# A change to a kernel

A Trainium2 kernel in raw Bass. Each change is traced through the code before it is run; then its result is given, and at the end why.

## The inputs

From the reference program:

~~~python
D_MODEL = 1024
BATCH = 1
SEQ = 256
DEPTH = 2
N_MIXERS = 2
SB_HEADS = 16
SB_HEAD_DIM = D_MODEL // SB_HEADS
SB_BLOCK = 128
RET_HEADS = 4
RET_QK_DIM = D_MODEL // RET_HEADS
RET_V_DIM = 2 * D_MODEL // RET_HEADS
RET_CHUNK = 128
ROPE_BASE = 10000.0
MLP_HIDDEN = 4 * D_MODEL
RMS_EPS = 1e-6
GN_EPS = 1e-6
N_SB_LAYERS = (DEPTH + N_MIXERS - 1) // N_MIXERS
N_RET_LAYERS = DEPTH // N_MIXERS
F32 = jnp.float32
DEPTH_2 = 1
N_META = 16
BLOCK = 128
PAD = BLOCK - N_META
EPS = 1e-6
NEG_INF = -1e30
H_A = 8
DK_A = 128
DV_A = 128
CONV_K = 4
CHUNK = 64
H_B = 8
DH_B = 128
FORGET_BIAS = 2.0
N_KEYS = 128
N_EXPERTS = N_KEYS * N_KEYS
H_P = 8
D_QP = 256
TOPK = 16
PEER_BLOCK = 256
A_QK = H_A * DK_A
A_V = H_A * DV_A
B_W = H_B * DH_B
BRANCH_W = A_V
CONV_CH = 2 * A_QK + A_V
IN_SIZES = (CONV_CH, A_V, H_A, H_A, 3 * B_W, H_B, 2 * D_MODEL)
IN_COLS = 2 * A_QK + 2 * A_V + 2 * H_A + 3 * B_W + H_B + 2 * D_MODEL
_drawn_inputs = setup_inputs
def setup_inputs(seed=0):
    out = dict(first_inputs(seed))
    for name, value in second_inputs(seed + 1).items():
        if name != "x":
            out[name + "_2"] = value
    return out
def setup_inputs(seed=0):
    import zlib
    import numpy as np
    out = dict(_drawn_inputs(seed))
    spreads = {}
    factors = {'norm_mix_2': 4.606,
     'o_norm_a_2': 8.0,
     'q_norm_b_2': 8.0,
     'k_norm_b_2': 8.0,
     'f_bias_2': 4.861,
     'norm_ffn_2': 8.0,
     'peer_wq_2': 4.04,
     'peer_sub_keys_2': 3.98,
     'expert_u_2': 4.446,
     'expert_v_2': 4.003}
    for name, (base, spread) in spreads.items():
        noise = np.random.default_rng([zlib.crc32(name.encode()), seed]).standard_normal(out[name].shape)
        drawn = base * np.exp(spread * noise) if base else spread * noise
        out[name] = jnp.asarray(drawn.astype(out[name].dtype))
    for name, factor in factors.items():
        out[name] = (out[name] * factor).astype(out[name].dtype)
    return out
~~~

## The kernel

This version passes the check below. Parts that the changes do not touch are left out, as marked.

~~~python
from contextlib import ExitStack
import numpy as np
import concourse.bass as bass
from concourse import mybir
F32 = mybir.dt.float32
F32R = mybir.dt.float32r
I32 = mybir.dt.int32
U32 = mybir.dt.uint32
ALU = mybir.AluOpType
ACT = mybir.ActivationFunctionType
AX = mybir.AxisListType.X
P = 128
D = 1024
KD = D // P
S = 256
NT = S // P
META = 16
SM = META + S
# ... lines 19 to 21 left out
H2, DH = 8, 128
HG = 4
CONV_K = 4
CONV_CH = 3 * H2 * DH
KEYS, TOPK, PEER_H = 128, 16, 8
EPS = 1e-6
BANK = 512
# ... lines 29 to 35 stand in the diff
LN_EXP = "natural_log_exp_and_others"
TILES = [(0, META), (META, P), (META + P, P)]
FIRST_BLOCK = ("sb_keep", "sb_cap", "cos", "sin", "decay", "g_final")
PEER_ONLY = ("g_peer", "keys")
def cols_blocks(w):
    k, n = w.shape
    return w.reshape(KD, P, n // COLS_W, COLS_W).transpose(2, 1, 0, 3).reshape(-1, P, BLK)
def rows_blocks(w):
    k, n = w.shape
    w = w.reshape(k // (ROWS_K * P), ROWS_K, P, n // BANK, BANK)
# ... lines 46 to 48 left out
def weight_stream(a):
    w_in = a["w_in_2"][0]
    at = np.cumsum([0, CONV_CH, D, H2, H2, CONV_CH, H2, 2 * D])
# ... lines 52 to 66 left out
    where, at = {}, 0
# ... lines 68 to 77 left out
    before = (p < f)
# ... lines 79 to 99 left out
def vectors(a):
# ... lines 101 to 110 left out
    rows = {"g_final": a["g_final"], "g_peer": a["norm_ffn_2"][0]}
# ... lines 112 to 114 left out
class Signal:
    def __init__(self, nc, name):
        self.sem, self.start, self.total = nc.alloc_semaphore(name), {}, 0
# ... lines 118 to 120 left out
    def at(self, stage, k):
        return self.start[stage] + k
class Steps:
    def __init__(self, nc, name):
        self.sem, self.n = nc.alloc_semaphore(name), 0
    def of(self, ins):
        ins.then_inc(self.sem, 1)
        self.n += 1
        return ins
class Dense:
    def __init__(self, name, first, n):
        self.name, self.first, self.n = name, first, n
# ... lines 133 to 142 left out
class Program:
    def __init__(self, nc, ins, out, where):
        self.nc, self.ins, self.out, self.where = nc, ins, out, where
        self.pe, self.dve, self.act, self.pool, self.sp = nc.tensor, nc.vector, nc.scalar, nc.gpsimd, nc.sync
        self.memory()
        self.signals()
    def place(self, name, shape, dt=F32):
        n = 4 * int(np.prod(shape[1:]))
        t = self.nc.alloc_sbuf_tensor_at(name, shape, dt, offset=self.top)
        self.top += (n + 31) // 32 * 32
        self.most = max(self.most, self.top)
        return t
    def place_constants(self, group):
        t = self.place("sb_" + group, [P, self.ins["constants_" + group].shape[1]])
        for name, (rows, at, n) in self.where[group].items():
            self.C[name] = t[0:rows, at:at + n]
        return t
    def memory(self):
        nc = self.nc
# ... lines 162 to 177 stand in the diff
        stage = self.top
        self.normed = {}
        for name, n in NORMS:
            if name not in ("final", "peer"):
                self.top = stage
                self.normed[name] = self.place("normed_" + name, [P, n, D])
        self.top = stage
        self.sb_qk = self.place("sb_qk", [P, 16, S])
        self.sb_v = self.place("sb_v", [P, NT, D])
# ... lines 187 to 191 left out
        self.top = stage
# ... lines 193 to 195 left out
        self.top = stage
# ... lines 197 to 203 left out
        self.top = keep
        self.ret_o = [self.place("ret_" + n, [P, 2 * KD, S], F32R) for n in ("hi", "lo")]
        self.top = late
# ... lines 207 to 216 left out
        self.top = delta
# ... lines 218 to 231 left out
        self.top = mixer
        self.z = self.place("zT", [P, H2, S])
        self.z_sq = self.place("zs", [P, H2, S])
        self.top = mixer
        self.fa_qkv = self.place("fa_qkv", [P, 3 * H2, SM])
        self.fa_v = self.place("fa_v", [P, 3, H2 * P])
        self.fa_sq = self.place("fa_sq", [P, 2, H2, SM])
        self.fa_x = [self.place(f"fa_x{b}", [P, SM]) for b in range(4)]
        self.fa_p = [self.place(f"fa_p{b}", [P, 3, P]) for b in range(2)]
        self.fa_stat = self.place("fa_stat", [P, 16, 4])
        self.top = mixer
# ... lines 243 to 274 stand in the diff
        s = lambda name: Signal(nc, name)
        self.x_landed = nc.alloc_semaphore("x_landed")
        self.always_landed = nc.alloc_semaphore("always_landed")
        self.first_landed = nc.alloc_semaphore("first_landed")
        self.meta_landed = nc.alloc_semaphore("meta_landed")
        self.peer_landed = nc.alloc_semaphore("peer_landed")
        self.stored = nc.alloc_semaphore("stored")
        self.block_full = [nc.alloc_semaphore(f"block_full{i}") for i in range(SLOTS)]
        self.hi_made = nc.alloc_semaphore("block_hi_made")
        self.lo_made = nc.alloc_semaphore("block_lo_made")
        self.blocks_read = nc.alloc_semaphore("blocks_read")
        self.power_set = nc.alloc_semaphore("power_set")
        self.v_step, self.a_step, self.g_step = (Steps(nc, n + "_step") for n in ("vector", "scalar", "gpsimd"))
        self.st, at = {}, 0
# ... lines 289 to 291 left out
        self.freed_v, self.freed_a = s("cols_banks_freed_by_vector"), s("cols_banks_freed_by_scalar")
# ... lines 293 to 318 left out
        self.sb_scaled = nc.alloc_semaphore("sb_q_scaled")
        (self.sb_logits, self.sb_copied, self.sb_neg, self.sb_exp, self.sb_log, self.sb_soft, self.sb_kept, self.sb_sums,
         self.sb_diff, self.sb_capped, self.sb_weights, self.sb_values, self.sb_out_hi, self.sb_out_lo) = (
            nc.alloc_semaphore("sb_" + n) for n in (
                "logits", "copied", "neg_abs", "exp_made", "log_made", "softplus", "kept", "sums", "diff", "capped",
                "weights_made", "values", "out_hi", "out_lo"))
        (self.ret_rot_q, self.ret_rot_k, self.ret_silu, self.ret_scores, self.ret_decayed, self.ret_values, self.ret_var,
         self.ret_root, self.ret_gated) = (nc.alloc_semaphore("ret_" + n) for n in (
            "q_rotated", "k_rotated", "silu", "scores", "decayed", "values", "variance", "root", "gated"))
        (self.small_hi_made, self.small_lo_made, self.small_done, self.lam_exp_b, self.lam_exp_a, self.lam_y, self.lam_soft,
         self.lam_cum, self.lam_eg, self.lam_tail, self.lam_ready, self.tok_turned, self.tok_ready) = (
            nc.alloc_semaphore(n) for n in (
                "small_hi", "small_lo", "small_rows", "lam_exp_b", "lam_exp_a", "lam_y", "lam_soft", "lam_cum", "lam_eg",
                "lam_tail", "lam_ready", "tok_turned", "tok_ready"))
        self.conv_silu = nc.alloc_semaphore("conv_silu")
        self.conv_moved = nc.alloc_semaphore("conv_padded")
# ... lines 335 to 341 left out
        names = {"rows": 3, "rows_used": 3, "gam": 3, "prod": 3, "prod_used": 3, "turn": 3, "turn_used": 3, "masked": 3, "attn": 2,
                 "back": 3, "A": 3, "eye": 3, "T0": 2, "T0_pool": 1, "B": 15, "M": 15, "M1": 15, "Z": 15, "T": 15, "ks": 2,
                 "rhs": 2, "pv": 3, "vn": 3, "sp": 3, "po": 2, "state": 3, "out": 2}
# ... lines 345 to 348 left out
        self.z_gated = nc.alloc_semaphore("z_gated")
        (self.fa_turned, self.fa_moved, self.fa_gain, self.fa_scores, self.fa_shift, self.fa_max, self.fa_exp, self.fa_probs,
         self.fa_back, self.fa_pT, self.fa_values, self.fa_out) = (nc.alloc_semaphore("fa_" + n) for n in (
            "v_turned", "v_moved", "gain", "scores", "shifted", "max", "exp_made", "probs", "probs_turned", "probs_moved",
            "values", "out"))
        self.branch_hi = nc.alloc_semaphore("branch_hi_made")
        self.branch_lo = nc.alloc_semaphore("branch_lo_made")
# ... lines 356 to 364 stand in the diff
    def bank(self, b, width=BANK):
        return self.psum[:, b * BANK:b * BANK + width]
    def banks(self, first, n, width=BANK):
        return self.psum[:, first * BANK:(first + n) * BANK].rearrange("p (b n) -> p b n", b=n)[:, :, 0:width]
    def sync_blocks(self):
        w = self.ins["weights"]
        for b in range(N_BLOCKS):
            if b >= SLOTS:
                self.sp.wait_ge(self.lo_made, PARTS * (b - SLOTS + 1))
            self.sp.dma_start(self.raw[b % SLOTS][:, :], w[b]).then_inc(self.block_full[b % SLOTS], 16)
    def scalar_split(self, b):
        if b >= N_BLOCKS:
            return
        n = BLK // PARTS
        self.act.wait_ge(self.block_full[b % SLOTS], 16 * (b // SLOTS + 1))
        if b >= SLOTS:
            self.act.wait_ge(self.blocks_read, b - SLOTS + 1)
        for p in range(PARTS):
            f = slice(p * n, (p + 1) * n)
            self.act.activation(self.w_hi[b % SLOTS][:, f], self.raw[b % SLOTS][:, f], ACT.Copy).then_inc(self.hi_made, 1)
    def vector_split(self, b):
        if b >= N_BLOCKS:
            return
        n = BLK // PARTS
        for p in range(PARTS):
            f = slice(p * n, (p + 1) * n)
            self.dve.wait_ge(self.hi_made, PARTS * b + p + 1)
            self.dve.tensor_tensor(self.w_lo[b % SLOTS][:, f], self.raw[b % SLOTS][:, f], self.w_hi[b % SLOTS][:, f],
                                   ALU.subtract).then_inc(self.lo_made, 1)
    def product(self, out, w, x, first, last):
        (wh, wl), (xh, xl) = w, x
        self.pe.matmul(out, wh, xh, start=first, stop=False)
        self.pe.matmul(out, wh, xl, start=False, stop=False)
        return self.pe.matmul(out, wl, xh, start=False, stop=last)
    def tensor_cols(self, name, x, width, by_vector, by_scalar):
        pe, st = self.pe, self.st[name]
        xh, xl = x
        for s in range(st.n):
            b = st.first + s
            pe.wait_ge(self.lo_made, PARTS * (b + 1))
            if s >= 4 and by_vector:
                pe.wait_ge(self.freed_v.sem, self.freed_v.at(name, s - 3))
            if s >= 4 and by_scalar:
                pe.wait_ge(self.freed_a.sem, self.freed_a.at(name, s - 3))
            w = [y[b % SLOTS][:, :].rearrange("p (k n) -> p k n", k=KD) for y in (self.w_hi, self.w_lo)]
            for sub in range(2):
                f = slice(sub * P, (sub + 1) * P)
                for k in range(KD):
                    mm = self.product(self.bank(2 * (s % 4) + sub, width), [y[:, k, f] for y in w],
                                      (xh[:, k, 0:width], xl[:, k, 0:width]), k == 0, k == KD - 1)
            mm.then_inc(self.blocks_read, 1)
# ... lines 416 to 418 left out
        pe, st, halves = self.pe, self.st[name], HALVES[name]
# ... lines 420 to 436 left out
        st = self.st[name]
# ... lines 438 to 440 left out
        st, halves = self.st[name], HALVES[name]
# ... lines 442 to 454 left out
    def scalar_put(self, name, dst, width):
        st = self.st[name]
        for s in range(st.n):
            self.act.wait_ge(self.blocks_read, st.first + s + 1)
            self.scalar_split(st.first + s + SLOTS)
            self.act.activation(dst[:, 2 * s + 1, :], self.cols_bank(s, width)[:, 1, :], ACT.Copy).then_inc(self.freed_a.sem, 1)
    def vector_put(self, name, dst, width):
        st = self.st[name]
        for s in range(st.n):
            self.dve.wait_ge(self.blocks_read, st.first + s + 1)
            self.vector_split(st.first + s + SLOTS)
            self.dve.tensor_copy(dst[:, 2 * s, :], self.cols_bank(s, width)[:, 0, :]).then_inc(self.freed_v.sem, 1)
# ... lines 467 to 476 left out
    def scalar_squares(self, name):
        for j, (ap, n, _) in enumerate(self.norm_tiles(name)):
            if j % 2 == 1:
                self.act.activation(self.psum[0:n, j * D:(j + 1) * D], ap, ACT.Square,
                                    accum_out=self.stat[0:n, j:j + 1]).then_inc(self.squared_a.sem, 1)
# ... lines 482 to 681 left out
        st = self.st[up]
# ... lines 683 to 696 left out
        st = self.st[up]
# ... lines 698 to 706 left out
    def tensor_retention(self):
# ... lines 708 to 719 left out
        def scores(hd):
            b = self.bank(hd % 2)
            if hd >= 2:
                pe.wait_ge(self.ret_decayed, hd - 1)
            for key, (q0, o) in enumerate(((0, 0), (P, S))):
                for k in range(2):
                    mm = pe.matmul(b[:, o:o + S - q0], rot[:, 8 + 2 * hd + k, key * P:key * P + P],
                                   rot[:, 2 * hd + k, q0:S], start=(k == 0), stop=(k == 1))
            mm.then_inc(self.ret_scores, 1)
# ... lines 729 to 765 left out
        for half, op in ((0, ALU.subtract), (1, ALU.add)):
# ... lines 767 to 835 left out
            dve.wait_ge(self.rooted.sem, self.rooted.at("final", t + 1))
# ... lines 837 to 848 left out
    def scalar_small(self):
        act, C, row = self.act, self.C, self.row
# ... lines 851 to 856 left out
        for i in range(2):
            if i:
                act.wait_ge(self.lam_cum, 1)
                act.activation(row("eG"), row("G"), ACT.Exp).then_inc(self.lam_eg, 1)
                for c, n in TILES:
                    act.activation(row("tail")[:, c:c + n], row("G")[:, c:c + n], ACT.Exp, scale=-1.0,
                                   bias=row("G")[:, c + n - 1:c + n]).then_inc(self.lam_tail, 1)
# ... lines 864 to 867 left out
    def vector_small(self):
        dve, C, row, step = self.dve, self.C, self.row, self.v_step
        def then(ins):
            step.of(ins)
            dve.wait_ge(step.sem, step.n)
# ... lines 873 to 901 left out
    def tensor_token_columns(self):
        pe, ps = self.pe, self.bank(3)
# ... lines 904 to 910 left out
    def vector_token_columns(self):
        dve, ps, w = self.dve, self.bank(3), 4 * H2
# ... lines 913 to 929 left out
    def vector_row_sums(self, name, n, width, total, eps):
        for j in range(n):
            rows, sums = self.lam[:, 9 - j, 0:width], self.bank(7 - j, width)[0:H2, :]
            self.dve.wait_ge(self.rms_sums.sem, self.rms_sums.at(name, j + 1))
            self.dve.tensor_scalar(rows, sums, 1.0 / total, eps, ALU.mult, ALU.add).then_inc(self.rms_read.sem, 1)
    def scalar_row_roots(self, name, n, width):
        act = self.act
        for j in range(n):
            rows = self.lam[:, 9 - j, 0:width]
# ... lines 939 to 942 left out
    def tensor_row_scale(self, name, n, width):
        pe = self.pe
        for j in range(n):
            rows = self.lam[:, 9 - j, 0:width]
# ... lines 947 to 965 left out
        st = self.st["conv"]
# ... lines 967 to 973 left out
    def tensor_cols_after(self, name, x, width, s0, after):
        pe, st = self.pe, self.st[name]
        xh, xl = x
# ... lines 977 to 991 left out
        act, pad, st = self.act, CONV_K - 1, self.st["conv"]
# ... lines 993 to 1010 left out
    def vector_conv(self):
        dve, pad, st, step = self.dve, CONV_K - 1, self.st["conv"], self.v_step
        w = self.C["conv"].rearrange("p (c k) -> p c k", k=CONV_K)
        for s in range(st.n):
# ... lines 1015 to 1017 left out
            for tap in range(CONV_K):
                for sub in range(2):
# ... lines 1020 to 1023 left out
                    else:
                        dve.wait_ge(step.sem, value[sub])
                        ins = dve.scalar_tensor_tensor(out, x, wt, out, ALU.mult, ALU.add)
# ... lines 1027 to 1035 left out
    def of(self, name, t):
        x = self.d_meta[name][:, :] if t == 0 else self.d_wide[name][:, t - 1, :]
        return x.rearrange("p (h n) -> p h n", h=HG)
    def each(self, constant, n, at=0):
# ... lines 1040 to 1042 left out
    LEVELS = (4, 7, 7)
# ... lines 1044 to 1046 left out
        return sum(len(self.active(l)) for l in range(1, lvl)) + self.active(lvl).index(t) + 1
    def tensor_delta(self, group):
        pe, C, d = self.pe, self.C, self.d
# ... lines 1050 to 1058 left out
            mm.then_inc(d["rows"].sem, 1)
# ... lines 1060 to 1073 left out
                pe.transpose(kt[:, hh * P:(hh + 1) * P], k[:, hh, tile], C["ident"][:, :])
                mm = pe.transpose(vt[:, hh * P:(hh + 1) * P], v[:, hh, tile], C["ident"][:, :])
# ... lines 1076 to 1083 left out
        for lvl in range(1, 7):
            for t in self.active(lvl):
                n, i = TILES[t][1], self.level_count(lvl, t)
                b, tt = self.of("dB", t), self.of("dTT", t)
                ps = self.bank([6, 0, 3][t])[0:n, :]
# ... lines 1089 to 1108 left out
        for t, (c, n) in enumerate(TILES):
# ... lines 1110 to 1125 left out
            ps = self.bank(2)
            for hh in range(HG):
                mm = pe.matmul(ps[:, H[hh]], self.d_ktail[0:n, t, H[hh]], self.d_vn[0:n, H[hh]], start=True, stop=True)
            mm.then_inc(d["sp"].sem, 1)
# ... lines 1130 to 1164 left out
    def vector_delta(self, group):
        dve, d, step = self.dve, self.d, self.v_step
# ... lines 1167 to 1170 left out
        for j, name in enumerate(("beta", "eG", "G")):
            first = HG * (j % 2)
            rows = self.banks(first, HG, SM)
# ... lines 1174 to 1189 left out
        for t, (c, n) in enumerate(TILES):
# ... lines 1191 to 1195 left out
            first = dve.tensor_tensor(at, kk[:, 0:HG * n].rearrange("p (h n) -> p h n", h=HG), self.d_gam[0:n, :, tile], ALU.mult)
# ... lines 1197 to 1225 left out
        for lvl in range(1, 7):
            for t in self.active(lvl):
                n, i, final = TILES[t][1], self.level_count(lvl, t), lvl == self.LEVELS[t] - 1
# ... lines 1229 to 1240 left out
        for t, (c, n) in enumerate(TILES):
# ... lines 1242 to 1250 left out
            ps = self.bank(2)
# ... lines 1252 to 1266 left out
        pool, d, step = self.pool, self.d, self.g_step
# ... lines 1268 to 1295 left out
        act, st = self.act, self.st["delta_z"]
# ... lines 1297 to 1304 left out
        dve, st = self.dve, self.st["delta_z"]
# ... lines 1306 to 1316 left out
    UNITS = [(h, t) for h in range(H2) for t in range(NT)]
    def tensor_forgetting(self):
        pe, C = self.pe, self.C
        q, k, v = self.fa_parts()
        st = self.st["fa_qkv"]
# ... lines 1322 to 1330 left out
        for t, (c, n) in enumerate(TILES):
            for half in range(2):
                ps = self.bank(j)[0:n, :]
# ... lines 1334 to 1338 left out
        for i in range(len(self.UNITS) + 3):
            u = i
            if u < len(self.UNITS):
                h, t = self.UNITS[u]
                w = META + P * (t + 1)
                ps = self.bank(u % 4, w)
# ... lines 1345 to 1349 left out
            if 0 <= u < len(self.UNITS):
                h, t = self.UNITS[u]
                ps, x = self.bank(4 + u % 2), self.fa_x[u % 4]
# ... lines 1353 to 1370 left out
    def scalar_forgetting(self):
# ... lines 1372 to 1385 left out
        for i in range(len(self.UNITS) + 2):
            u = i - 2
            if 0 <= u < len(self.UNITS):
                h, t = self.UNITS[u]
                ps, p = self.bank(4 + u % 2), self.fa_p[u % 2]
# ... lines 1391 to 1402 left out
        dve, C, step = self.dve, self.C, self.v_step
# ... lines 1404 to 1447 left out
    def scalar_merge(self):
        act, gates, y = self.act, self.gates, self.y
        act.wait_ge(self.fa_out, len(self.UNITS))
        for o, pair in zip((self.oaT, self.obT), self.branch):
            act.activation(pair[0][:, :, :], o[:, :, :], ACT.Copy).then_inc(self.branch_hi, 1)
        st = self.st["gates"]
        for s in range(st.n):
            act.wait_ge(self.blocks_read, st.first + s + 1)
            self.scalar_split(st.first + s + SLOTS)
            act.activation(gates[:, 2 * s + 1, :], self.cols_bank(s, S)[:, 1, :], ACT.Sigmoid).then_inc(self.freed_a.sem, 1)
            act.wait_ge(self.freed_v.sem, self.freed_v.at("gates", s + 1))
            act.activation(gates[:, 2 * s, :], gates[:, 2 * s, :], ACT.Sigmoid).then_inc(self.cols_done_a.sem, 1)
        for name in ("branch_a", "branch_b"):
            st = self.st[name]
            for s in range(st.n):
                at = slice(KD * (name == "branch_b") + 2 * s, KD * (name == "branch_b") + 2 * s + 2)
                act.wait_ge(self.blocks_read, st.first + s + 1)
                self.scalar_split(st.first + s + SLOTS)
                act.activation(y[:, at, :], self.cols_bank(s, S), ACT.Copy).then_inc(self.freed_a.sem, 1)
                if name == "branch_b":
                    act.wait_ge(self.merged, s + 1)
                    act.activation(self.branch[0][0][:, 2 * s:2 * s + 2, :], y[:, 2 * s:2 * s + 2, :], ACT.Copy).then_inc(self.merged_hi, 1)
        self.scalar_rows("mix_out")
    def vector_merge(self):
        dve, gates, y, step = self.dve, self.gates, self.y, self.v_step
# ... lines 1473 to 1475 left out
        st = self.st["gates"]
        for s in range(st.n):
            dve.wait_ge(self.blocks_read, st.first + s + 1)
            self.vector_split(st.first + s + SLOTS)
            dve.tensor_copy(gates[:, 2 * s, :], self.cols_bank(s, S)[:, 0, :]).then_inc(self.freed_v.sem, 1)
        dve.wait_ge(self.cols_done_a.sem, self.cols_done_a.at("gates", 8))
        st = self.st["branch_a"]
        for s in range(st.n):
            at = slice(2 * s, 2 * s + 2)
            self.vector_split(st.first + s + SLOTS)
            dve.wait_ge(self.freed_a.sem, self.freed_a.at("branch_a", s + 1))
            dve.tensor_tensor(y[:, at, :], y[:, at, :], gates[:, at, :], ALU.mult).then_inc(self.cols_done_v.sem, 1)
        dve.wait_ge(self.cols_done_v.sem, self.cols_done_v.at("branch_a", 4))
        st = self.st["branch_b"]
        for s in range(st.n):
            at, at_b = slice(2 * s, 2 * s + 2), slice(KD + 2 * s, KD + 2 * s + 2)
            self.vector_split(st.first + s + SLOTS)
            dve.wait_ge(self.freed_a.sem, self.freed_a.at("branch_b", s + 1))
            step.of(dve.tensor_tensor(y[:, at_b, :], y[:, at_b, :], gates[:, at_b, :], ALU.mult))
            dve.wait_ge(step.sem, step.n)
            dve.tensor_tensor(y[:, at, :], y[:, at, :], y[:, at_b, :], ALU.add).then_inc(self.merged, 1)
            dve.wait_ge(self.merged_hi, s + 1)
            dve.tensor_tensor(self.branch[0][1][:, at, :], y[:, at, :], self.branch[0][0][:, at, :],
# ... lines 1499 to 1564 stand in the diff
            dve.wait_ge(self.rooted.sem, self.rooted.at("peer", t + 1))
# ... lines 1566 to 1587 stand in the diff
        def then(ins):
            step.of(ins)
            dve.wait_ge(step.sem, step.n)
        def top16(values, rest, val, idx):
            then(dve.max(val[:, 0:8], values))
            step.of(dve.max_index(idx[:, 0:8], val[:, 0:8], values))
# ... lines 1594 to 1609 stand in the diff
        for j in range(2):
            then(dve.tensor_tensor(self.hot[:, j], self.C["iota"][:, None, :].to_broadcast([P, TOPK, TOPK]),
# ... lines 1612 to 1665 stand in the diff
        self.tensor_stick()
        self.tensor_mlp(0)
        self.tensor_retention()
        self.tensor_mlp(1)
        self.tensor_norm("mixer")
        self.tensor_small()
        self.tensor_conv()
# ... lines 1673 to 1680 left out
    def scalar_program(self):
        act = self.act
        act.dma_start(self.h[:, :, :], self.ins["x"].rearrange("o (t p) d -> p (o t) d", p=P)).then_inc(self.x_landed, 16)
        act.dma_start(self.t_always[:, :], self.ins["constants_always"]).then_inc(self.always_landed, 16)
        act.dma_start(self.t_first[:, :], self.ins["constants_first"]).then_inc(self.first_landed, 16)
        act.dma_start(self.meta[:, :], self.ins["meta"]).then_inc(self.meta_landed, 16)
# ... lines 1687 to 1699 left out
        act.wait_ge(self.normed_v.sem, self.normed_v.at("final", 2))
# ... lines 1701 to 1711 left out
        act.dma_start(self.t_peer[:, :], self.ins["constants_peer"]).then_inc(self.peer_landed, 16)
        self.scalar_experts()
    def vector_program(self):
# ... lines 1715 to 1728 left out
        dve.wait_ge(self.normed_v.sem, self.normed_v.at("final", 2))
# ... lines 1730 to 1743 left out
    def gpsimd_program(self):
# ... lines 1745 to 1752 left out
        self.gpsimd_roots("final")
# ... lines 1754 to 1758 left out
        self.sync_program()
        self.tensor_program()
        self.scalar_program()
        self.vector_program()
        self.gpsimd_program()
def program(nc, ins, out, where):
    with nc.allow_non_contiguous_dma(reason="layouts"):
# ... lines 1766 to 1773 stand in the diff
    where = {}
    for group, names in groups.items():
        arrays["constants_" + group], where[group] = pack({n: every[n] for n in names})
    return {name: np.ascontiguousarray(v) for name, v in arrays.items()}, where
def kernel(**inputs):
    import concourse.bacc as bacc
    from concourse.bass_utils import run_bass_kernel_spmd
    arrays, where = host_arrays({k: np.asarray(v) for k, v in inputs.items()})
    nc = bacc.Bacc("TRN2", target_bir_lowering=False, num_devices=1)
    ins = {name: nc.dram_tensor(name, v.shape, mybir.dt.from_np(v.dtype), kind="ExternalInput").ap()
           for name, v in arrays.items()}
    out = nc.dram_tensor("out", (1, S, D), F32, kind="ExternalOutput").ap()
    program(nc, ins, out, where)
    r = run_bass_kernel_spmd(nc, [arrays], core_ids=[0])
    return r.results[0]["out"]
~~~

## The check

Each version is built for the chip and then run in the instruction-level simulator with its race detector on. The run must end, and the outputs must be finite and agree with the reference within bounds. A version can fail by a data race, a semaphore race, a deadlock, NaN or inf, wrong values, a read of memory that it has not written, or a refusal by the build. The simulator fills memory that was never written with NaN and refuses most reads of bytes that still belong to an earlier tile.

## Change 1, to the kernel above

~~~diff
--- before.py
+++ after.py
@@ -29,7 +29,10 @@
 BLK = 2048
 SLOTS = 2
 PARTS = 2
-NU = 8
+NUV = 16
+EARLY = 8
+UNITS = PEER_H * NT
+GROUPS = [((0, 8), (8, 16))] * (UNITS - 1) + [((0, 8), (8, 12), (12, 14), (14, 16))]
 NEG = -1.0e30
 COLS_W = BLK // KD
 ROWS_K = BLK // BANK
@@ -162,16 +165,21 @@
         self.top = self.most = (nc.sbuf_base + 63) // 32 * 32
         self.C = {}
         self.psum = nc.alloc_psum_tensor("banks", [P, 8 * BANK], F32)
+        slots = self.top
         self.raw = [self.place(f"weights{s}", [P, BLK]) for s in range(SLOTS)]
         self.w_hi = [self.place(f"weights_hi{s}", [P, BLK], F32R) for s in range(SLOTS)]
         self.w_lo = [self.place(f"weights_lo{s}", [P, BLK], F32R) for s in range(SLOTS)]
+        after_slots = self.top
         self.h = self.place("h", [P, NT, D])
+        after_h = self.top
         self.x = [self.place(n, [P, KD, SM], F32R) for n in ("x_hi", "x_lo")]
+        after_x = self.top
         self.stat = self.place("stat", [P, 16])
         self.rstd = self.place("rstd", [P, 4])
         self.power = self.place("power", [P, 1])
         self.ret_stat = self.place("ret_stat", [P, NT * RET_H, 12])
         self.t_always = self.place_constants("always")
+        before_meta = self.top
         self.meta = self.place("meta_rows", [META, D])
         late = self.top
         self.t_first = self.place_constants("first")
@@ -243,32 +251,37 @@
         self.gates = self.place("gates", [P, 2 * KD, S])
         self.y = self.place("branch_y", [P, 2 * KD, S])
         self.branch = [[self.place(f"branch_{n}{b}", [P, KD, S], F32R) for n in ("hi", "lo")] for b in range(2)]
-        self.top = late
+        self.top = before_meta
         self.t_peer = self.place_constants("peer")
         self.tokens = self.place("tokens", [P, NT, D])
         self.scores = self.place("key_scores", [P, NT, 2 * PEER_H * KEYS])
-        rows = self.top
-        self.queries = self.place("queries", [P, 2 * PEER_H, S])
-        self.top = rows
-        self.u_rows = [self.place(f"u_rows{j}", [P, D]) for j in range(NU)]
-        self.v_rows = [self.place(f"v_rows{j}", [P, D]) for j in range(NU)]
+        self.queries = self.place("queries", [P, 2, 2, S])
         self.pick_from = self.place("pick_from", [P, 2 * KEYS])
+        rest = self.top
         self.pick_rest = self.place("pick_rest", [P, 2 * KEYS])
+        self.top = rest
+        self.hot = self.place("hot", [P, 2, TOPK, TOPK])
         self.best = self.place("best", [P, 2, TOPK])
         self.best_at = self.place("best_at", [P, 2, TOPK], U32)
         self.best_atf = self.place("best_atf", [P, 2, TOPK])
         self.cand_at = self.place("cand_at", [P, TOPK], U32)
         self.part = self.place("part", [P, 2, TOPK], U32)
         self.partf = self.place("partf", [P, 2, TOPK])
-        self.hot = self.place("hot", [P, 2, TOPK, TOPK])
         self.half_index = self.place("half_index", [P, 2, TOPK])
-        self.soft = self.place("soft", [P, NT, 4])
-        self.cand = [self.place(f"top{t}", [P, TOPK]) for t in range(NT)]
-        self.index = [self.place(f"index{t}", [P, TOPK], I32) for t in range(NT)]
-        self.gate = [self.place(f"gate{t}", [P, TOPK]) for t in range(NT)]
-        self.act_in = [self.place(f"act_in{t}", [P, TOPK]) for t in range(NT)]
-        self.coef = [self.place(f"coef{t}", [P, TOPK]) for t in range(NT)]
+        self.soft = self.place("soft", [P, UNITS, 3])
+        self.cand = self.place("top", [P, UNITS, TOPK])
+        self.index = self.place("index", [P, UNITS, TOPK], I32)
+        self.gate = self.place("gate", [P, UNITS, TOPK])
+        self.act_in = self.place("act_in", [P, UNITS, TOPK])
+        self.coef = self.place("coef", [P, UNITS, TOPK])
         self.diag = self.place("diag", [P, TOPK, P])
+        self.uv = [self.place(f"uv_rows{j}", [P, 2 * D]) for j in range(EARLY)]
+        self.top = slots
+        self.uv += [self.place(f"uv_rows{EARLY + j}", [P, 2 * D]) for j in range(3 * SLOTS)]
+        assert self.top <= after_slots
+        self.top = after_h
+        self.uv += [self.place(f"uv_rows{EARLY + 3 * SLOTS + j}", [P, 2 * D]) for j in range(NUV - EARLY - 3 * SLOTS)]
+        assert self.top <= after_x
         assert self.most <= nc.sbuf_top, (self.most, nc.sbuf_top)
     def signals(self):
         nc = self.nc
@@ -356,9 +369,7 @@
         self.merged = nc.alloc_semaphore("branches_added")
         self.merged_hi = nc.alloc_semaphore("merged_hi")
         self.keyed, self.scored = nc.alloc_semaphore("key_products"), nc.alloc_semaphore("key_scores_moved")
-        self.seeded = nc.alloc_semaphore("sums_seeded")
-        self.u_in = [nc.alloc_semaphore(f"u_landed{j}") for j in range(NU)]
-        self.v_in = [nc.alloc_semaphore(f"v_landed{j}") for j in range(NU)]
+        self.uv_in = [nc.alloc_semaphore(f"uv_landed{j}") for j in range(NUV)]
         (self.indexed, self.neg_top, self.gate_exp, self.dots, self.gelu, self.coefs, self.diags, self.added, self.final) = (
             nc.alloc_semaphore(n) for n in ("indices", "neg_top", "gate_exp", "dots", "gelu", "coefs", "diagonals", "rows_added",
                                             "h_final"))
@@ -1499,66 +1510,91 @@
                               ALU.subtract).then_inc(self.cols_done_v.sem, 1)
         self.vector_rows("mix_out", KD, self.add_to_h)
     def tensor_experts(self):
-        pe, qh, keys = self.pe, self.queries, self.C["keys"]
+        pe, st, keys = self.pe, self.st["queries"], self.C["keys"]
         pe.wait_ge(self.normed_v.sem, self.normed_v.at("peer", 2))
         self.tensor_turn("peer", [(self.tokens[:, t, :], P, t * P) for t in range(NT)], KD)
         pe.wait_ge(self.turned_lo.sem, self.turned_lo.at("peer", KD))
-        self.tensor_cols("queries", self.x, S, True, True)
-        pe.wait_ge(self.freed_v.sem, self.freed_v.at("queries", 8))
-        pe.wait_ge(self.freed_a.sem, self.freed_a.at("queries", 8))
         pe.wait_ge(self.peer_landed, 16)
-        for t in range(NT):
-            for b in range(4):
-                ps = self.bank(4 * t + b)
-                for j in range(4):
-                    c = 4 * b + j
-                    mm = pe.matmul(ps[:, j * KEYS:(j + 1) * KEYS], qh[:, c, t * P:(t + 1) * P],
-                                   keys[:, c * KEYS:(c + 1) * KEYS], start=True, stop=True)
-                mm.then_inc(self.keyed, 1)
-        pe.wait_ge(self.scored, 8)
-        for t in range(NT):
-            for half in range(2):
-                mm = pe.matmul(self.bank(2 * t + half), self.C["ident"][:, :], self.h[:, t, half * BANK:(half + 1) * BANK],
-                               start=True, stop=False, skip_group_check=True)
-        mm.then_inc(self.seeded, 1)
-        for u in range(PEER_H * NT):
+        def scores(s):
+            ps = self.bank(4 + 2 * (s % 2))
+            pe.wait_ge(self.freed_v.sem, self.freed_v.at("queries", s + 1))
+            pe.wait_ge(self.freed_a.sem, self.freed_a.at("queries", s + 1))
+            for t in range(NT):
+                for j in range(2):
+                    o, c = (2 * t + j) * KEYS, 2 * s + j
+                    mm = pe.matmul(ps[:, o:o + KEYS], self.queries[:, s % 2, j, t * P:(t + 1) * P], keys[:, c * KEYS:(c + 1) * KEYS],
+                                   start=True, stop=True)
+            mm.then_inc(self.keyed, 1)
+        xh, xl = self.x
+        for s in range(st.n):
+            b = st.first + s
+            pe.wait_ge(self.lo_made, PARTS * (b + 1))
+            if s >= 2:
+                pe.wait_ge(self.scored, s - 1)
+            w = [y[b % SLOTS][:, :].rearrange("p (k n) -> p k n", k=KD) for y in (self.w_hi, self.w_lo)]
+            for sub in range(2):
+                f = slice(sub * P, (sub + 1) * P)
+                for k in range(KD):
+                    mm = self.product(self.bank(4 + 2 * (s % 2) + sub, S), [y[:, k, f] for y in w],
+                                      (xh[:, k, 0:S], xl[:, k, 0:S]), k == 0, k == KD - 1)
+            mm.then_inc(self.blocks_read, 1)
+            if s == 0:
+                scores(0)
+            elif s >= 2:
+                scores(s - 1)
+        scores(st.n - 1)
+        for u in range(UNITS):
             t = u % NT
             for k in range(TOPK):
                 n = u * TOPK + k
                 pe.wait_ge(self.diags, n + 1)
-                pe.wait_ge(self.v_in[n % NU], 16 * (n // NU + 1))
+                pe.wait_ge(self.uv_in[n % NUV], 16 * (n // NUV + 1))
                 for half in range(2):
-                    mm = pe.matmul(self.bank(2 * t + half), self.diag[:, k, :], self.v_rows[n % NU][:, half * BANK:(half + 1) * BANK],
-                                   start=False, stop=False, skip_group_check=True)
+                    f = slice(D + half * BANK, D + (half + 1) * BANK)
+                    mm = pe.matmul(self.bank(2 * t + half), self.diag[:, k, :], self.uv[n % NUV][:, f],
+                                   start=(u < NT and k == 0), stop=(u >= UNITS - NT and k == TOPK - 1), skip_group_check=True)
                 mm.then_inc(self.added, 1)
+    def query_bank(self, s, sub):
+        return self.bank(4 + 2 * (s % 2) + sub, S)
     def scalar_experts(self):
-        act = self.act
+        act, st = self.act, self.st["queries"]
         self.scalar_squares("peer")
         self.scalar_turned("peer", self.x, S, KD)
-        self.scalar_put("queries", self.queries, S)
-        for u in range(PEER_H * NT):
-            if u >= NT:
-                self.scalar_unit(u - NT)
+        def scored(s):
+            act.wait_ge(self.keyed, s + 1)
+            ps = self.bank(4 + 2 * (s % 2)).rearrange("p (t n) -> p t n", t=NT)
+            act.activation(self.scores[:, :, s * 2 * KEYS:(s + 1) * 2 * KEYS], ps, ACT.Copy).then_inc(self.scored, 1)
+        for s in range(st.n):
+            act.wait_ge(self.blocks_read, st.first + s + 1)
+            act.activation(self.queries[:, s % 2, 1, :], self.query_bank(s, 1), ACT.Copy).then_inc(self.freed_a.sem, 1)
+            if s == 0:
+                scored(0)
+            elif s >= 2:
+                scored(s - 1)
+        scored(st.n - 1)
+        for u in range(NT):
             self.scalar_gate(u)
-        for u in range((PEER_H - 1) * NT, PEER_H * NT):
-            self.scalar_unit(u)
+        for u in range(UNITS):
+            for g, (k0, k1) in enumerate(GROUPS[u]):
+                self.scalar_group(u, g, k0, k1)
+                if g == 0 and u + NT < UNITS:
+                    self.scalar_gate(u + NT)
     def scalar_gate(self, u):
-        t = u % NT
         self.act.wait_ge(self.neg_top, u + 1)
-        self.act.activation(self.gate[t][:, :], self.cand[t][:, :], ACT.Exp, bias=self.soft[:, t, 0:1],
-                            accum_out=self.soft[:, t, 1:2]).then_inc(self.gate_exp, 1)
-    def scalar_unit(self, u):
-        act, t = self.act, u % NT
-        act.wait_ge(self.dots, TOPK * (u + 1))
-        act.activation(self.coef[t][:, :], self.act_in[t][:, :], ACT.Gelu).then_inc(self.gelu, 1)
-        act.wait_ge(self.coefs, u + 1)
-        for k in range(TOPK):
+        self.act.activation(self.gate[:, u, :], self.cand[:, u, :], ACT.Exp, bias=self.soft[:, u, 0:1],
+                            accum_out=self.soft[:, u, 1:2]).then_inc(self.gate_exp, 1)
+    def scalar_group(self, u, g, k0, k1):
+        act = self.act
+        act.wait_ge(self.dots, u * TOPK + k1)
+        act.activation(self.coef[:, u, k0:k1], self.act_in[:, u, k0:k1], ACT.Gelu).then_inc(self.gelu, 1)
+        act.wait_ge(self.coefs, sum(len(x) for x in GROUPS[:u]) + g + 1)
+        for k in range(k0, k1):
             n = u * TOPK + k
             if n >= TOPK:
                 act.wait_ge(self.added, n - TOPK + 1)
-            act.activation(self.diag[:, k, :], self.C["ident"][:, :], ACT.Copy, scale=self.coef[t][:, k:k + 1]).then_inc(self.diags, 1)
+            act.activation(self.diag[:, k, :], self.C["ident"][:, :], ACT.Copy, scale=self.coef[:, u, k:k + 1]).then_inc(self.diags, 1)
     def vector_experts(self):
-        dve = self.dve
+        dve, st = self.dve, self.st["queries"]
         self.vector_squares("peer")
         dve.wait_ge(self.peer_landed, 16)
         for t in range(NT):
@@ -1566,22 +1602,25 @@
             dve.scalar_tensor_tensor(self.tokens[:, t, :], self.h[:, t, :], self.rstd[:, t:t + 1], self.C["g_peer"], ALU.mult,
                                      ALU.mult).then_inc(self.normed_v.sem, 1)
         self.vector_turned("peer", self.x, S, KD)
-        self.vector_put("queries", self.queries, S)
-        for n in range(8):
-            t, b = n // 4, n % 4
-            dve.wait_ge(self.keyed, n + 1)
-            dve.tensor_copy(self.scores[:, t, b * BANK:(b + 1) * BANK], self.bank(4 * t + b)).then_inc(self.scored, 1)
-        dve.wait_ge(self.scored, 8)
-        for u in range(NT):
-            self.vector_choose(u)
-        for u in range(PEER_H * NT):
-            self.vector_unit(u)
-            if u + NT < PEER_H * NT:
-                self.vector_choose(u + NT)
-        dve.wait_ge(self.added, PEER_H * NT * TOPK)
-        for t in range(NT):
-            for half in range(2):
-                dve.tensor_copy(self.h[:, t, half * BANK:(half + 1) * BANK], self.bank(2 * t + half)).then_inc(self.final, 1)
+        for s in range(st.n):
+            dve.wait_ge(self.blocks_read, st.first + s + 1)
+            dve.tensor_copy(self.queries[:, s % 2, 0, :], self.query_bank(s, 0)).then_inc(self.freed_v.sem, 1)
+            self.vector_split(st.first + s + SLOTS)
+            if s in (0, 3):
+                self.vector_choose(s // 3)
+        for u in range(UNITS):
+            for g, (k0, k1) in enumerate(GROUPS[u]):
+                self.vector_group(u, g, k0, k1)
+                if g == 0 and u + NT < UNITS:
+                    self.vector_choose(u + NT)
+                if g == 0 and u == UNITS - 1:
+                    self.vector_sum(0)
+        self.vector_sum(1)
+    def vector_sum(self, t):
+        self.dve.wait_ge(self.added, (UNITS - NT + t + 1) * TOPK)
+        for half in range(2):
+            f = slice(half * BANK, (half + 1) * BANK)
+            self.dve.tensor_tensor(self.h[:, t, f], self.h[:, t, f], self.bank(2 * t + half), ALU.add).then_inc(self.final, 1)
     def vector_choose(self, u):
         dve, step, i, t = self.dve, self.v_step, u // NT, u % NT
         w, w2 = self.pick_from, self.pick_rest
@@ -1594,16 +1633,14 @@
             then(dve.match_replace(rest, val[:, 0:8], values, NEG))
             then(dve.max(val[:, 8:16], rest))
             then(dve.max_index(idx[:, 8:16], val[:, 8:16], rest))
-        then(dve.tensor_copy(w[:, :], self.scores[:, t, i * 2 * KEYS:(i + 1) * 2 * KEYS]))
+        dve.wait_ge(self.scored, i + 1)
         for j in range(2):
-            f = slice(j * KEYS, (j + 1) * KEYS)
-            top16(w[:, f], w2[:, f], self.best[:, j, :], self.best_at[:, j, :])
+            f = slice(i * 2 * KEYS + j * KEYS, i * 2 * KEYS + (j + 1) * KEYS)
+            top16(self.scores[:, t, f], w2[:, j * KEYS:(j + 1) * KEYS], self.best[:, j, :], self.best_at[:, j, :])
         then(dve.tensor_copy(self.best_atf[:, :, :], self.best_at[:, :, :]))
         then(dve.tensor_tensor(w[:, :].rearrange("p (a b) -> p a b", a=TOPK), self.best[:, 0, :, None].to_broadcast([P, TOPK, TOPK]),
                                self.best[:, 1, None, :].to_broadcast([P, TOPK, TOPK]), ALU.add))
-        if u >= NT:
-            dve.wait_ge(self.gate_exp, u - NT + 1)
-        top16(w[:, :], w2[:, :], self.cand[t], self.cand_at)
+        top16(w[:, :], w2[:, :], self.cand[:, u, :], self.cand_at)
         step.of(dve.tensor_scalar(self.part[:, 0, :], self.cand_at[:, :], 4, None, ALU.logical_shift_right))
         then(dve.tensor_scalar(self.part[:, 1, :], self.cand_at[:, :], TOPK - 1, None, ALU.bitwise_and))
         then(dve.tensor_copy(self.partf[:, :, :], self.part[:, :, :]))
@@ -1612,54 +1649,48 @@
                                    self.partf[:, j, :, None].to_broadcast([P, TOPK, TOPK]), ALU.is_equal))
             then(dve.tensor_tensor(self.hot[:, j], self.hot[:, j], self.best_atf[:, j, None, :].to_broadcast([P, TOPK, TOPK]), ALU.mult))
         then(dve.tensor_reduce(self.half_index[:, :, :], self.hot[:, :, :, :], AX, ALU.add))
-        if u >= NT:
-            for j in range(NU):
-                n = (u - NT) * TOPK + TOPK - NU + j
-                dve.wait_ge(self.v_in[n % NU], 16 * (n // NU + 1))
-        dve.scalar_tensor_tensor(self.index[t][:, :], self.half_index[:, 0, :], float(KEYS), self.half_index[:, 1, :], ALU.mult,
+        dve.scalar_tensor_tensor(self.index[:, u, :], self.half_index[:, 0, :], float(KEYS), self.half_index[:, 1, :], ALU.mult,
                                  ALU.add).then_inc(self.indexed, 1)
         dve.wait_ge(self.indexed, u + 1)
-        dve.tensor_scalar(self.soft[:, t, 0:1], self.cand[t][:, 0:1], -1.0, None, ALU.mult).then_inc(self.neg_top, 1)
-        dve.wait_ge(self.gate_exp, u + 1)
-        then(dve.reciprocal(self.soft[:, t, 2:3], self.soft[:, t, 1:2]))
-        then(dve.tensor_scalar(self.gate[t][:, :], self.gate[t][:, :], self.soft[:, t, 2:3], None, ALU.mult))
-    def vector_unit(self, u):
-        dve, t = self.dve, u % NT
-        for k in range(TOPK):
+        dve.tensor_scalar(self.soft[:, u, 0:1], self.cand[:, u, 0:1], -1.0, None, ALU.mult).then_inc(self.neg_top, 1)
+    def vector_group(self, u, g, k0, k1):
+        dve, t, step = self.dve, u % NT, self.v_step
+        for k in range(k0, k1):
             n = u * TOPK + k
-            rows = self.u_rows[n % NU][:, :]
-            dve.wait_ge(self.u_in[n % NU], 16 * (n // NU + 1))
+            rows = self.uv[n % NUV][:, 0:D]
+            dve.wait_ge(self.uv_in[n % NUV], 16 * (n // NUV + 1))
             dve.tensor_tensor_reduce(rows, rows, self.tokens[:, t, :], 1.0, 0.0, ALU.mult, ALU.add,
-                                     self.act_in[t][:, k:k + 1]).then_inc(self.dots, 1)
-        dve.wait_ge(self.gelu, u + 1)
-        dve.tensor_tensor(self.coef[t][:, :], self.coef[t][:, :], self.gate[t][:, :], ALU.mult).then_inc(self.coefs, 1)
-        dve.wait_ge(self.coefs, u + 1)
+                                     self.act_in[:, u, k:k + 1]).then_inc(self.dots, 1)
+        if g == 0:
+            dve.wait_ge(self.gate_exp, u + 1)
+            step.of(dve.reciprocal(self.soft[:, u, 2:3], self.soft[:, u, 1:2]))
+            dve.wait_ge(step.sem, step.n)
+        dve.wait_ge(self.gelu, sum(len(x) for x in GROUPS[:u]) + g + 1)
+        dve.scalar_tensor_tensor(self.coef[:, u, k0:k1], self.coef[:, u, k0:k1], self.soft[:, u, 2:3], self.gate[:, u, k0:k1],
+                                 ALU.mult, ALU.mult).then_inc(self.coefs, 1)
     def gpsimd_experts(self):
         pool = self.pool
         self.gpsimd_roots("peer")
-        pool.wait_ge(self.seeded, 1)
-        for u in range(PEER_H * NT):
-            t = u % NT
+        for u in range(UNITS):
             pool.wait_ge(self.indexed, u + 1)
             for k in range(TOPK):
                 n = u * TOPK + k
-                if n >= NU:
-                    pool.wait_ge(self.dots, n - NU + 1)
-                pool.indirect_dma_start(self.u_rows[n % NU][:, :], None, self.ins["expert_u"],
-                                        bass.IndirectOffsetOnAxis(ap=self.index[t][:, k:k + 1], axis=0)).then_inc(self.u_in[n % NU], 16)
-            for k in range(TOPK):
-                n = u * TOPK + k
-                if n >= NU:
-                    pool.wait_ge(self.added, n - NU + 1)
-                pool.indirect_dma_start(self.v_rows[n % NU][:, :], None, self.ins["expert_v"],
-                                        bass.IndirectOffsetOnAxis(ap=self.index[t][:, k:k + 1], axis=0)).then_inc(self.v_in[n % NU], 16)
+                if n == EARLY:
+                    pool.wait_ge(self.keyed, PEER_H)
+                if n >= NUV:
+                    pool.wait_ge(self.added, n - NUV + 1)
+                pool.indirect_dma_start(self.uv[n % NUV][:, :], None, self.ins["expert_uv"],
+                                        bass.IndirectOffsetOnAxis(ap=self.index[:, u, k:k + 1], axis=0)).then_inc(self.uv_in[n % NUV], 16)
     def sync_program(self):
         sp = self.sp
         self.sync_blocks()
-        sp.wait_ge(self.final, 4)
+        rows = self.out.rearrange("o (t p) d -> t p (o d)", p=P)
         for t in range(NT):
-            sp.dma_start(self.out.rearrange("o (t p) d -> t p (o d)", p=P)[t], self.h[:, t, :]).then_inc(self.stored, 16)
-        sp.wait_ge(self.stored, 16 * NT)
+            for half in range(2):
+                f = slice(half * BANK, (half + 1) * BANK)
+                sp.wait_ge(self.final, 2 * t + half + 1)
+                sp.dma_start(rows[t][:, f], self.h[:, t, f]).then_inc(self.stored, 16)
+        sp.wait_ge(self.stored, 16 * 2 * NT)
     def tensor_program(self):
         self.pe.wait_ge(self.always_landed, 16)
         xs = [y[:, :, META:SM] for y in self.x]
@@ -1766,8 +1797,8 @@
         Program(nc, ins, out, where).build()
 def host_arrays(a):
     weights, small = weight_stream(a)
-    arrays = {"x": a["x"], "meta": a["meta_tokens_2"], "expert_u": a["expert_u_2"][0],
-              "expert_v": a["expert_v_2"][0], "weights": weights}
+    arrays = {"x": a["x"], "meta": a["meta_tokens_2"], "weights": weights,
+              "expert_uv": np.concatenate([a["expert_u_2"][0], a["expert_v_2"][0]], 1)}
     every = {**shape_constants(), **vectors(a), "small": small}
     groups = {"first": FIRST_BLOCK, "peer": PEER_ONLY}
     groups["always"] = [n for n in every if n not in FIRST_BLOCK and n not in PEER_ONLY]
~~~

### Trace

1. Diff in order.
   - Constants: `NU = 8` becomes `NUV = 16`, `EARLY = 8`, `UNITS = 16`, and `GROUPS`.
   - Memory: the peer area starts at `before_meta`, `queries` shrinks to `[P, 2, 2, S]`, `hot` overlays `pick_rest`, and per-unit arrays appear. Sixteen `uv` rows appear: 8 after `diag`, 6 over the weight slots, 2 over `x`.
   - Signals: `uv_in[16]` replaces `u_in`/`v_in`, and `seeded` goes.
   - `tensor_experts`: its own query loop on banks 4..7, interleaved key scores, and sums in banks 0..3 started by the first diagonal.
   - `scalar_experts`: its own query loop, score copies, and `scalar_group`.
   - `vector_experts`: its own query loop, choices inside it, `vector_group`, and `vector_sum`.
   - `gpsimd_experts`: one gather per row. `sync_program`: four stores.
   - Host: `expert_uv` is a concatenation on axis 1.

2. Overlay sizes. The slots hold 6 tiles of 2048 x 4 = 8192 B, 49152 in all, and six `uv` rows of 2048 x 4 B are 49152, so the first assert holds. `x` is 2 x 8 x 272 x 4 = 17408 B against 2 x 8192 = 16384, so the second holds. The list has 8 + 6 + 2 = 16 entries, equal to `NUV`. The full space total needs the width of `t_always`, whose lines are left out, so it cannot be formed.

3. `hot` over `pick_rest`: 2048 B over 1024 B, with `best` placed after `hot`. `hot` is written after the last `top16`, whose final `max_index` goes through `then`. The next `match_replace` into `w2` follows the `tensor_reduce`, also under `then`. Closed by those waits.

4. Gathers over the slots and `x`. At `n == EARLY` GpSimd does `pool.wait_ge(self.keyed, PEER_H)`, that is 8. `keyed` is incremented by the last matmul of each `scores(s)`, and `scores(7)` is issued after every query product. The Trainium skill's TensorE page says matmuls start and complete in program order, so the slots and `x` have been read. The splits lie behind `lo_made`, which PE waited on. Closed for readers and writers. Reuse for `n >= 16` waits `added >= n - 15`, and the matmul behind `added` waits on `diags`, which follows the dot that used the same row. Closed.

5. PE query loop, by hand. With F = `st.first`:
   - s = 0 waits `lo_made >= 2(F+1)`, uses banks 4 and 5, increments `blocks_read` to F+1, then `scores(0)` waits `freed_v` and `freed_a` for s = 0.
   - s = 1 waits `lo_made >= 2(F+2)`, uses banks 6 and 7, and gives `blocks_read` F+2.
   - s = 2 waits `scored >= 1` and `lo_made >= 2(F+3)`.
   - s = 7 waits `scored >= 6` and `lo_made >= 2(F+8)`.
   The open question is who makes `lo_made` reach 2(F+3).

6. `lo_made` comes from `vector_split(b)`, which first does `self.dve.wait_ge(self.hi_made, PARTS * b + p + 1)`. The new vector loop still calls `self.vector_split(st.first + s + SLOTS)`, so at s = 0 it handles block F+2 and waits `hi_made >= 2(F+2)+1 = 2F+5`.

7. `hi_made` is incremented in `scalar_split(b)`, two per block. The removed line was `self.scalar_put("queries", self.queries, S)`, and `scalar_put` contains `self.scalar_split(st.first + s + SLOTS)`. For s = 0..5 that produced the hi parts of blocks F+2..F+7, the remaining query blocks. The new ACT loop reads: `act.wait_ge(self.blocks_read, st.first + s + 1)`, then the copy into `self.queries[:, s % 2, 1, :]` with `freed_a`, then `scored(...)`. No `scalar_split` stands in it, nor in `scored`, `scalar_gate` or `scalar_group`.

8. Could another call supply them? Before the loop ACT runs `scalar_squares("peer")`, printed without a split, and `scalar_turned("peer", ...)`, whose body is left out but unchanged. Each stage splits SLOTS = 2 blocks ahead, so `hi_made` stands at 2(F+2) when the queries begin. In addition, `scalar_split(F+2)` waits `blocks_read >= F+1`, which PE gives only at query s = 0. PE reaches that after `turned_lo` for "peer", so a split inside the turn stage would have blocked, and the old `scalar_put` would have split the same block twice. The increments are therefore missing. The `b >= N_BLOCKS` return does not excuse them, because PE itself consumes blocks F+2..F+7.

9. State that follows.
   - DVE completes `queries` copy s = 0 (`freed_v`) and stops at `hi_made >= 2F+5` with the value 2F+4. It never reaches `vector_choose(0)`.
   - PE finishes s = 0, `scores(0)` and s = 1. At s = 2 it stops at `lo_made >= 2F+6` with the value 2F+4.
   - ACT copies s = 0, does `scored(0)` and copies s = 1. At s = 2 it waits `blocks_read >= F+3` with the value F+2.
   - GpSimd waits `indexed >= 1` with the value 0.
   - SP, even after its last block load, waits `final >= 1`; with b = F+4 it needs `lo_made >= 2(F+3)`.
   No engine is left to increment `hi_made`, so all five queues stand still on every schedule.

10. Is there a failure before that point? Query banks 4..7 in s = 0 and 1: the score matmuls of `scores(0)` overwrite bank 4 only after `freed_v` and `freed_a` show both query copies done. ACT reads bank 4 after `keyed >= 1`. Product s = 1 uses banks 6 and 7, away from both. Closed by the freed waits and `keyed`.

11. The moved `t_peer` now overlaps `meta` and the start of `t_first`. Its DMA is issued late on ACT, and the waits in front of it are left out, so nothing is concluded there. `tokens` is written after `peer_landed`, which covers the same issue point.

12. Remaining places. `vector_sum(0)` waits `added >= 15 x 16 = 240`, with the last of tile 0 being u = 14; the second waits 256. `final` runs 1..4 against `2 * t + half + 1`. `GROUPS` counts for unit 15 are 31..34 for `gelu` and `coefs`, matching on both engines. `start` at u < 2, k = 0 clears each bank of 0..3 once. The U columns are 0:D and the V columns D:2D, as in the host concatenation.

13. Weighing: the counts, overlays and groups close. The dropped weight split on ACT does not, and it stalls every schedule before any expert row is gathered. The forecast is a hang with DVE waiting on `hi_made`, PE on `lo_made` and ACT on `blocks_read`. A space refusal or a race at the moved constants is only possible, not shown.

Verdict before the run: it deadlocks (chance of passing: 3 in 100).

### Result

The version deadlocked.

~~~text
DeadlockException: Deadlock detected!
simulate(): machine quiescent with 29 timeline(s) still parked — deadlock:
  core 0 I-11270: parked on SemWait { wait: SyncWait { sync_type: semaphore, id: 110, ant_name: Some("blocks_read"), wait_mode: sem_ge_imm, wait_value: Some(163), wait_reg: None }, receive_overhead_ns: 8 }
  core 0 I-14046: parked on SemWait { wait: SyncWait { sync_type: semaphore, id: 108, ant_name: Some("block_hi_made"), wait_mode: sem_ge_imm, wait_value: Some(325), wait_reg: None }, receive_overhead_ns: 7 }
[cut]
~~~

## Trying a fix

Steps 7 to 9 found this fault: with `F` = 160, `blocks_read` 163 is ACT's F + 3 and `block_hi_made` 325 is DVE's 2F + 5. The message's remainder is cut. The new ACT query loop has to supply one `scalar_split` per stage.

~~~diff
--- before.py
+++ after.py
@@ -1567,4 +1567,5 @@
         for s in range(st.n):
             act.wait_ge(self.blocks_read, st.first + s + 1)
+            self.scalar_split(st.first + s + SLOTS)
             act.activation(self.queries[:, s % 2, 1, :], self.query_bank(s, 1), ACT.Copy).then_inc(self.freed_a.sem, 1)
             if s == 0:
~~~

Each query stage again makes two hi parts, so DVE can make the lo parts and PE can take the next block. The split waits for `blocks_read` and a load behind earlier `lo_made` counts, so no cycle arises, and the slots are overwritten only after `keyed` reaches 8. The build passed its space assertion. The remaining risk is a race at the moved `t_peer`, or in the expert phase, which the hang hid. Chance of passing: 84 in 100.

The patched version passed the check.

The run confirms that the restored split lets the version end with no race and right values; it was not run on a chip. The patch cures the fault and gives up no part of the change. In the forecast, "Each query stage again makes two hi parts" goes too far: stages 0 to 5 make the parts of the remaining query blocks, and the two later calls name blocks past the stage's eight.

## Why change 1 failed

The rule that decides the case is that a wait ends only if its count has been reached or the increments that it lacks can still come; it follows from the code. Before the change, the call of `scalar_split` inside `scalar_put` supplied them on ACT. A chip would hang too: the Trainium skill's page on debugging hangs lists unsatisfiable semaphore waits as a cause.

The trace in hindsight. The trace reached the real cause. Step 7 decided it, and steps 6 and 9 gave the waits that the message shows. Step 8 leaned on the left-out body of `scalar_turned`, and its argument through `turned_lo` and `blocks_read >= F+1` goes too far: a split would block there only if it stood before the last work that `turned_lo` needs from ACT. The conclusion of the step holds, since the old `scalar_put` would have split the same block again, and in the message DVE still waits for the first hi part of block F + 2. Steps 2 and 11 left the space total and the constants moved over `meta` open. The patched version keeps both layouts and passed, so the check objects to neither.

To carry over. When a shared helper call is replaced by a hand-written loop, list every side job inside the helper, such as splitting the next weight block, and find each one again, on the same engine or on another one that keeps its order. Compare the partner engine's new loop, which here kept its own split.
